# A change to a kernel

A Trainium2 kernel in raw Bass. Each change is traced through the code before it is run; then its result is given, and at the end why.

## The inputs

From the reference program:

~~~python
D_MODEL = 2048
BATCH = 1
SEQ = 256
DEPTH = 2
DEC_BATCH = 8
DEC_SEQ = 1
PAST_LEN = 2048
PAGE_SIZE = 128
HEAD_DIM = 128
BRANCH_W = D_MODEL // 4
N_HEADS = BRANCH_W // HEAD_DIM
N_BRANCH = 5
CONV_W = 4
CONV_DIM = 4 * BRANCH_W
CHUNK = 64
QBLOCK = 64
DSA_TOPK = 256
IDX_HEADS = 8
IDX_DIM = 64
LRU_C = 8.0
ROPE_THETA = 10000.0
N_MEM = 256
LN_EPS = 1e-5
NORM_EPS = 1e-6
DEEPNORM_ALPHA = (2 * DEPTH) ** 0.25
DEEPNORM_BETA = (8 * DEPTH) ** -0.25
IN_SPLITS = (CONV_DIM, BRANCH_W, N_HEADS, N_HEADS,
             BRANCH_W, BRANCH_W, BRANCH_W, BRANCH_W, IDX_HEADS * IDX_DIM, IDX_DIM, IDX_HEADS,
             BRANCH_W, BRANCH_W, BRANCH_W, BRANCH_W,
             BRANCH_W,
             BRANCH_W, BRANCH_W,
             N_BRANCH * D_MODEL)
N_IN = sum(IN_SPLITS)
kernel_name = 'hybrid_gdn_dsa_retnet_rglru_step'
~~~

The reference program's inputs, by name, type and shape:

~~~text
x_prompt: float32 [1, 256, 2048]
x_sample: float32 [8, 1, 2048]
cache_conv: float32 [2, 8, 3, 2048]
cache_dsa_k: float32 [2, 160, 128, 4, 128]
cache_dsa_v: float32 [2, 160, 128, 4, 128]
cache_dsa_idx_k: float32 [2, 160, 128, 64]
cache_mem_k: float32 [2, 8, 256, 4, 128]
cache_mem_v: float32 [2, 8, 256, 4, 128]
state_gdn: float32 [2, 8, 4, 128, 128]
state_ret: float32 [2, 8, 4, 128, 128]
state_lru: float32 [2, 8, 512]
page_table: int32 [8, 16]
mem_prompt: float32 [1, 256, 2048]
w_in: float32 [2, 2048, 19024]
conv_w: float32 [2, 4, 2048]
conv_b: float32 [2, 2048]
gdn_a_log: float32 [2, 4]
gdn_dt_bias: float32 [2, 4]
gdn_norm_w: float32 [2, 128]
lru_lambda: float32 [2, 512]
lru_w_r: float32 [2, 4, 128, 128]
lru_b_r: float32 [2, 512]
lru_w_i: float32 [2, 4, 128, 128]
lru_b_i: float32 [2, 512]
w_mem_kv: float32 [2, 2048, 1024]
w_branch: float32 [2, 5, 512, 2048]
w_out: float32 [2, 2048, 2048]
ln_g: float32 [2, 2048]
ln_b: float32 [2, 2048]
~~~

## The kernel

This version passes the check below. Parts that the changes do not touch are left out, as marked.

~~~python
import math
from contextlib import ExitStack
from itertools import islice
from collections import namedtuple
import numpy as np
import concourse.bass as bass
from concourse import mybir
ALU = mybir.AluOpType
ACT = mybir.ActivationFunctionType
AX = mybir.AxisListType
F32 = mybir.dt.float32
F32R = mybir.dt.float32r
U32 = mybir.dt.uint32
I32 = mybir.dt.int32
P = 128
# ... lines 16 to 18 left out
NH = 4
# ... lines 20 to 22 left out
NB = 8
T = NP + NB
NMEM = 256
# ... lines 26 to 28 left out
IH, ID = 8, 64
# ... lines 30 to 37 left out
CPS = W // P
SCALE = HD ** -0.5
WSCALE = (IH * ID) ** -0.5
ALPHA = (2 * DEPTH) ** 0.25
LN_EPS, NORM_EPS = 1e-5, 1e-6
BIG = 1e30
TAKEN = -2.0 ** 127
LRU_C = 8.0
GQ, GK, GV, LX, RQ, RK, RV, DQ, DK, DV, DZ, RZ, LZ, IQ, MQ, MZ, GZ = range(17)
COL = {GQ: 0, GK: 512, GV: 1024, LX: 1536, GZ: 2048, DQ: 2568, DK: 3080, DV: 3592, DZ: 4104, IQ: 4616,
       RQ: 5200, RK: 5712, RV: 6224, RZ: 6736, LZ: 7248, MQ: 7760, MZ: 8272}
COL_NARROW, COL_GATE = ((2560, 8), (5128, 72)), 8784
PLACE = {GQ: 0, GK: 1, GV: 2, RQ: 3, RK: 4, RV: 5, DQ: 6, DK: 7, DV: 8, DZ: 9, RZ: 10, LZ: 11, IQ: 12, MQ: 13, GZ: 13,
         MZ: 14, LX: 14}
# ... lines 52 to 57 stand in the diff
    chunks = []
    def project(*slots):
        chunks.extend(("in", s, m) for s in slots for m in range(CPS))
    def gates(n):
        chunks.extend(("gate", n, m) for m in range(KC))
    project(MQ)
    chunks.extend(("narrow", 0, m) for m in range(2))
    chunks.extend(("mem", 0, m) for m in range(2 * CPS))
    project(MZ, IQ, DQ, RQ, GQ, GK, GV, GZ, RK, RV)
    gates(0)
    project(LX, RZ, LZ, DK, DV, DZ)
    for n in range(1, len(BRANCH)):
# ... lines 70 to 72 left out
CHUNKS = plan()
# ... lines 74 to 84 left out
            n[s] += 1
            out.append((s, n[s]))
    return out
FREED = _freed()
MEMKV_READY, NARROW_READY = (FREED[FIRST_RESULT[max(i for i, x in enumerate(CHUNKS) if x[0] == kind)]][1]
                             for kind in ("mem", "narrow"))
def landed(p):
    return 16 * (p // NRING + 1)
def lo_count(p):
    return 2 * SPLIT_N[p // 2] + p % 2 + 1
def spent(p):
    return ("chunk_mm", products(p // 2)) if p % 2 else ("half_mm", p // 2 + 1)
# ... lines 97 to 103 stand in the diff
    at, parts = {}, []
    def add(name, a):
        a = np.asarray(a, np.float32)
        if a.shape[0] < P:
            a = np.concatenate([a, np.zeros((P - a.shape[0], a.shape[1]), np.float32)])
        at[name] = (sum(p.shape[1] for p in parts), a.shape[1])
        parts.append(a)
    i = np.arange(P)
    eye = np.eye(P)
    add("ident", eye)
    add("tri", i[:, None] <= i[None, :])
    add("ones", np.ones((P, P)))
    def rot(half, heads):
        m = np.zeros((P, P))
        for h in range(heads):
            for d in range(half):
                a, b = 2 * half * h + d, 2 * half * h + half + d
# ... lines 121 to 135 left out
    for dim in (HD, ID):
        half = dim // 2
        inv = (np.float32(10000.0) ** (-np.arange(half, dtype=np.float32) / np.float32(half))).astype(np.float32)
        ang = (pos[None, :] * inv[:, None]).astype(np.float32)
        reps = P // half
# ... lines 141 to 173 left out
def trunk(nc, a, o, at, fixed_w):
    n_pool = a.cache_dsa_k.shape[1]
    with ExitStack() as ctx:
        def sb(name, shape, dt=F32):
            return ctx.enter_context(nc.sbuf_tensor(name, shape, dt))
        TMP = 2112
# ... lines 180 to 185 left out
        work = sb("work", [P, TMP + PLACES * CPS * T])
# ... lines 187 to 198 left out
        mb = ctx.enter_context(nc.psum_tensor("mb", [P, 4, 512], F32))
        bb = ctx.enter_context(nc.psum_tensor("bb", [P, 4, 512], F32))
# ... lines 201 to 203 left out
        ident, ones = tb("ident"), tb("ones")
# ... lines 205 to 207 left out
        id8 = ident[0:NB, 0:NB]
        hbase = TMP
        def H(slot):
            b0 = hbase + PLACE[slot] * CPS * T
            return work[:, b0:b0 + CPS * T].rearrange("p (c n) -> p c n", n=T)
        def area(slot, off, n):
            b0 = hbase + PLACE[slot] * CPS * T + off
            return work[:, b0:b0 + n]
        tmpA = work[:, 0:CPS * T].rearrange("p (c n) -> p c n", n=T)
        tmpB = work[:, CPS * T:2 * CPS * T].rearrange("p (c n) -> p c n", n=T)
        tmps = [tmpA, tmpB]
        r1 = area(RK, 0, D)
        r2 = area(DQ, 0, W)
        memrow = area(GQ, 0, 2 * D).rearrange("p (t n) -> p t n", t=2)
        memT = area(DK, 0, KC * NMEM).rearrange("p (c n) -> p c n", n=NMEM)
        xrow = memrow
        pti = area(DK, 0, 1 + NB * NPG).bitcast(I32)
        xnew = area(GQ, 0, KC * T).rearrange("p (c n) -> p c n", n=T)
        yrow = area(RK, 0, 2 * D).rearrange("p (t n) -> p t n", t=2)
        ysrow = area(DV, 0, D)
# ... lines 228 to 230 left out
        def sm(n, parts=P):
            used[0] += n
            assert used[0] <= 1040
            return small[0:parts, used[0] - n:used[0]]
        abT = sm(T, NB)
        ikw = sm(T, 72)
        cols = sm(2, NB)
        negA = sm(1, NB)
        normw = sm(1)
        sp4 = sm(CPS)
        sn4 = sm(CPS)
        gbt = sm(32).rearrange("p (k t r) -> p k t r", k=2, t=2)
        gct = sm(2 * NH).rearrange("p (t h) -> p t h", t=2)
        ktl = sm(2 * NH).rearrange("p (t h) -> p t h", t=2)
        egb = sm(2 * IH * NB).rearrange("p (k h b) -> p k h b", k=2, h=IH)
# ... lines 246 to 252 stand in the diff
        ptf = sm(1)
        goff = sm(9)
        rowf = sm(16)
        kvprod = sm(NH * NB)
        nsel, nsc = sm(1, NB), sm(1, NB)
        sgn, kth, num, need, eoff, foff = (sm(1) for _ in range(6))
        hit, cnt, thr = sm(7), sm(7), sm(7)
        prefix, numU = sm(1).bitcast(U32), sm(1).bitcast(U32)
        n88 = sm(IH, NB)
        zT, spn, msk = (tmpA[0:NB, i_, :] for i_ in range(3))
        sln = spl = sm(CPS)
        spe, sle = spn, sln
        gate_mask, egs = msk[:, 0:128], msk[:, 128:144]
        def zarea(off, n, parts=P):
            return area(DK, off, n)[0:parts]
        def garea(off, n, parts=P):
            return area(GQ, off, n)[0:parts]
        def heads4(ap):
            return ap.rearrange("p (h x) -> p h x", h=NH)
        def prob(n):
            return heads4((zarea, garea)[n](0, NH * NP))
        def probT(n):
            return (zarea, garea)[n](1024, 1024).rearrange("p (s h q) -> p s h q", s=2, h=NH)
        relus = garea(0, IH * NP)
        pmask = garea(2048, 2 * NP).rearrange("p (t k) -> p t k", t=2)
        pscore = garea(2560, NP)
        vrow = work[:, 0:2 * W].rearrange("p (t n) -> p t n", t=2)
        ik = zarea(0, 2048).rearrange("p (i x) -> p i x", i=2)
        ikT, ikr = zarea(2048, 1024), zarea(3072, 1024)
        lw = zarea(4096, 2 * NB * IH, NB)
        qd = zarea(4224, IH * NB).rearrange("p (h b) -> p h b", h=IH)
        dt_all = zarea(0, 1536)
        dt0, dt1 = heads4(zarea(0, 1024)), heads4(zarea(1024, 512))
        amat = ymat = heads4(zarea(1536, W))
        atm, xinv, xinvT = (heads4(zarea(o_, W)) for o_ in (2048, 2560, 3072))
        bmat, btT = (heads4(zarea(o_, W)) for o_ in (3584, 4096))
        def tri_t(t):
            return heads4(zarea(4608, W) if t == 0 else stg[:, :])
        bv = work[:, 0:1024].rearrange("p (t n) -> p t n", t=2)
        kzA = work[:, 1024:2048].rearrange("p (t n) -> p t n", t=2)
        rt0, rt1 = heads4(garea(0, 1024)), heads4(garea(1024, 512))
        rv = garea(1536, 1024).rearrange("p (t n) -> p t n", t=2)
        kzC = work[:, 0:1024].rearrange("p (t n) -> p t n", t=2)
        def sbuf(n):
            return (zarea, garea)[n](0, 2048).rearrange("p (i b e) -> p i b e", i=2, b=NB)
        def vmask(n):
            return (zarea, garea)[n](2048, 1024, NB)
        def ktok(n):
            return work[0:NB, 0:W]
        def kq(n):
            return work[:, 512:576].rearrange("p (h b k) -> p h b k", h=NH, b=NB)
        def prod(n):
            return work[:, 576:608]
        def vnew(n):
            return work[:, 608:640].rearrange("p (h b) -> p h b", h=NH)
        qkb = work[:, 640:672].rearrange("p (h b) -> p h b", h=NH)
        s8 = [work[:, 672 + 8 * i_:680 + 8 * i_] for i_ in range(2)]
# ... lines 310 to 316 stand in the diff
        scs, ysc = memkv[:, 0:WIDE], memkv[:, WIDE:2 * WIDE]
        cmp = memkv[:, 2 * WIDE:9 * WIDE]
        above, equal, order, taken = (memkv[:, n * WIDE:(n + 1) * WIDE] for n in range(2, 6))
        earlier = memkv[:, 9 * WIDE:9 * WIDE + P]
        slotT = memkv[:, 9 * WIDE + P:9 * WIDE + 2 * P]
        together = memkv[:, 9 * WIDE + 2 * P:9 * WIDE + 3 * P]
        slotU = work[:, 0:P].bitcast(U32)
        hiloU = work[:, P:3 * P].bitcast(U32).rearrange("p (k n) -> p k n", k=2)
        hilo = work[:, 3 * P:5 * P].rearrange("p (k n) -> p k n", k=2)
        rowid, own = work[:, 5 * P:6 * P], work[:, 6 * P:7 * P]
        ids, idsT = work[:, 7 * P:7 * P + NPG], work[0:NPG, 8 * P:9 * P]
        own2 = work[:, 9 * P:11 * P]
        spread = work[0:NPG, 11 * P:13 * P].rearrange("p (t h x) -> p t h x", t=2, x=8)
        in_hi = garea(0, 2048).rearrange("p (g b x) -> p g b x", b=NB, g=NPG)
        in_lo = garea(2560, 2048).rearrange("p (b g x) -> p b g x", b=NB, g=NPG)
# ... lines 332 to 335 left out
        names = """tables x_in x_T x_ok pages_in pages_ok params_in mem_in param_T param_cols mem_T memT_ok half_mm chunk_mm stored
            small_a small_b small_c small_d small_e gt_mm gt_ok gc_mm dt_raw dt_ok tails tails_ok tail_out conv_done
            conv_act sq ss rs normed mean_mm rot_mm rot_ok ki_mm ki_ok qd_mm qd_ok new_mm new_ok ik_T ik_copied ik_mm
            ik_rel ik_sc sc_ok tk_ok tk_mm pidx_mm pidx_rel pidx_acc tok_mm tok_ok kk_mm kk_ok bt_mm bt_ok inv_T
            inv_at at_mm lvl_bt y_mm y_ok z_mm z_ok u_mm u_ok pt_mm pt_ok o_mm st_ok st_out kq_ok qk_mm qk_ok sk_mm
            vn_ok vt_mm vm_ok op_mm s_new s_out lw_in lru_mm lru_act lru_a lru_b lru_c lru_o lru_out h_mm h_rows
            lg_mm lg_ok ex_ok yc_ok hi_ok lo_ok xh_ok mh_ok ms_ok pr_ok pT_mm pT_ok ov_mm y_e qr_mm qr_ok qb_mm kv_used lt_mm lt_ok lx_ok lp_ok lpt_mm
            lpt_ok sv_mm sy_ok rows_ok rows_out rows_mm rows_copied tab_in gate_act merged_ok out_ok
            ln_sum ln_cen ln_sq ln_ss ln_rs ln_x y_out se_ok mean_ok memv_out lc_ok decays_in v_chain a_chain
            cp_out""".split()
        sem = namedtuple("Semaphores", names)(*[ctx.enter_context(nc.semaphore(n)) for n in names])
        by_name = dict(zip(names, sem))
        w_landed = [ctx.enter_context(nc.semaphore(f"w_landed{i}")) for i in range(NRING)]
        bw_landed = [ctx.enter_context(nc.semaphore(f"bw_landed{i}")) for i in range(2)]
# ... lines 350 to 356 stand in the diff
                n[0] += 1
                ins.then_inc(s, 1)
                eng.wait_ge(s, n[0])
            return link
        def clear_sems():
            nc.all_engine_barrier()
            nc.gpsimd.dma_reset()
            nc.all_engine_barrier()
            for i, s in enumerate(layer_sems):
                (nc.sync, nc.scalar, nc.tensor, nc.vector)[i % 4].sem_clear(s)
            nc.all_engine_barrier()
        with nc.Block() as block:
# ... lines 369 to 377 left out
            def _(pe):
                pe.wait_ge(sem.tables, 16)
                pe.wait_ge(sem.x_in, 32)
                for c in range(KC):
                    if c >= 4:
                        pe.wait_ge(sem.x_ok, c - 3)
                    for t in range(2):
                        pe.transpose(mb[:, c % 4, t * P:(t + 1) * P], xrow[:, t, c * P:(c + 1) * P], ident)
# ... lines 386 to 403 left out
        with nc.Fori(0, DEPTH) as l:
# ... lines 405 to 412 left out
            with nc.Block() as block:
                @block.sync
                def _(sp):
                    for i, (kind, x, m) in enumerate(CHUNKS):
                        if kind == "narrow":
                            c0, n = COL_NARROW[m]
                        else:
                            c0 = m * P + (COL[x] if kind == "in" else COL_GATE + BRANCH[x][0] * D if kind == "gate" else 0)
                            n = P
                        w = {"mem": w_mem, "out": w_out}.get(kind, w_in)
                        for h in range(2):
# ... lines 424 to 430 left out
                            sp.dma_start(ring[:, p % NRING, :, 0:n], w[:, h * HALF:(h + 1) * HALF, c0:c0 + n])\
                                .then_inc(w_landed[p % NRING], 16)
                        if i - 1 in GATE_N:
# ... lines 434 to 437 left out
                            sp.dma_start(bring[:, j % 2, :, :], w_branch[:, BRANCH[n][0], :, m * P:(m + 1) * P])\
                                .then_inc(bw_landed[j % 2], 16)
                @block.tensor
                def _(pe):
                    finished, planned = [0], [0]
                    def k_steps():
                        for i, (kind, x, m) in enumerate(CHUNKS):
# ... lines 445 to 449 left out
                            n = COL_NARROW[m][1] if kind == "narrow" else P
                            for q in range(KC):
                                first, last = q == 0, q == KC - 1
                                p, r = 2 * i + q // HALF, q % HALF
                                if r == 0:
                                    if kind == "mem":
                                        pe.wait_ge(w_landed[p % NRING], landed(p))
                                    else:
                                        pe.wait_ge(sem.lo_ok, lo_count(p))
                                if kind == "mem":
# ... lines 460 to 462 left out
                                    else:
                                        for t in range(2):
                                            mm = pe.matmul(bank[:, t * P:(t + 1) * P], memT[:, q, t * P:(t + 1) * P], w,
                                                           start=(first and t == 0), stop=last, skip_group_check=True)
                                else:
# ... lines 468 to 470 left out
                                    if kind == "out" and m == 0 and q % 4 == 0:
# ... lines 472 to 477 left out
                                if last:
                                    mm.then_inc(sem.chunk_mm, 1)
                                    finished[0] = i + (kind != "gate")
                                yield
                            if kind == "gate":
                                j = GATE_N[i]
                                pe.wait_ge(bw_landed[j % 2], 16 * (j // 2 + 1))
# ... lines 485 to 494 left out
                    def fill(n):
                        for _ in islice(weights, n):
                            pass
                    def stream(n=1):
                        planned[0] = len(CHUNKS) if n is None else planned[0] + n
                        while finished[0] < planned[0]:
                            fill(1)
                    def search():
# ... lines 503 to 520 left out
                        pe.transpose(bb[:, 1, 0:P], order[:, 0:PAGE], ident).then_inc(sem.tk_mm, 1)
# ... lines 522 to 527 left out
                    for c in range(KC):
                        pe.transpose(bb[:, 0, c * 31:(c + 1) * 31], r1[0:31, c * P:(c + 1) * P], ident[0:31, 0:31])
                    for c in range(CPS):
                        mm = pe.transpose(bb[:, 1, c * 11:(c + 1) * 11], r2[0:11, c * P:(c + 1) * P], ident[0:11, 0:11])
# ... lines 532 to 535 left out
                    for t in range(2):
                        for q in range(4):
# ... lines 538 to 540 left out
                            for c in range(4):
                                mm = pe.transpose(bb[:, n % 4, c * P:(c + 1) * P],
                                                  memrow[:, t, (4 * q + c) * P:(4 * q + c + 1) * P], ident)
# ... lines 544 to 547 left out
                    def to_rows(src, bank, cols_=(0, P)):
                        c0, c1 = cols_
                        for h in range(NH):
                            mm = pe.transpose(bb[0:c1 - c0, bank, h * P:(h + 1) * P], src[:, h, c0:c1], ident)
                        return mm
                    def attend(n, q, k, v):
                        for t in range(2):
# ... lines 555 to 562 left out
                            for s in range(2):
                                for h in range(NH):
                                    mm = pe.transpose(bb[:, 2 + s, h * P:(h + 1) * P],
                                                      prob(n)[:, h, s * P:(s + 1) * P], ident)
# ... lines 567 to 576 left out
                    def sample_attend(n, qslot):
# ... lines 578 to 580 left out
                        for b in range(NB):
                            if b >= 2:
                                pe.wait_ge(sem.kv_used, NB * n + b - 1)
# ... lines 584 to 587 left out
                        pe.wait_ge(sem.lx_ok, n + 1)
                        if n:
                            pe.matmul(bb[0:32, 2, 0:KS + 1], tb("rep_heads")[0:NB, :], maskrow, start=True, stop=True,
                                      skip_group_check=True)
                        for t in range(2):
                            mm = pe.matmul(bb[0:32, 2, t * P:(t + 1) * P], ls[:, 32 * t:32 * t + 32], ident,
                                           start=(n == 0), stop=True, skip_group_check=True)
                        if n:
                            mm = pe.matmul(bb[0:32, 2, KS:KS + 1], kvprod, ones[:, 0:1], start=False, stop=True,
                                           skip_group_check=True)
                        mm.then_inc(sem.lt_mm, 1)
                        stream(1)
                        pe.wait_ge(sem.lp_ok, n + 1)
                        for t in range(2):
                            mm = pe.transpose(bb[:, 3, 32 * t:32 * t + 32], lrow[:, t * P:(t + 1) * P], ident[0:32, 0:32])
                        if n:
                            mm = pe.matmul(bb[:, 3, 64:96], lrow[:, KS:KS + 1].to_broadcast([32, P]), ident[0:32, 0:32],
# ... lines 605 to 621 stand in the diff
                    stream(2)
                    attend(0, H(MQ), mkT, mvr)
                    pe.wait_ge(sem.stored, ready(MZ))
                    sample_attend(0, MQ)
                    stream(1)
                    pe.wait_ge(sem.small_e, 1)
                    for kind, src in enumerate((zT, abT)):
                        for t in range(2):
                            pe.transpose(bb[:, 0, (2 * kind + t) * 8:(2 * kind + t + 1) * 8],
                                         src[:, t * P:(t + 1) * P], id8)
                    mm = pe.matmul(bb[:, 1, 0:2 * IH * NB], ones[0:NB, :], gate_mask, start=True, stop=True)
                    mm.then_inc(sem.gt_mm, 1)
# ... lines 634 to 644 left out
                    for t in range(3):
                        m = P if t < 2 else NB
                        mm = pe.transpose(bb[0:m, 2, t * 72:(t + 1) * 72], ikw[0:72, t * P:t * P + m], ident[0:72, 0:72])
                    mm.then_inc(sem.ki_mm, 1)
                    stream(1)
                    for c in range(CPS):
                        for k, name in enumerate(("dup_lo", "dup_hi")):
                            j = 2 * c + k
                            pe.matmul(bb[:, 3, j * NB:(j + 1) * NB], tb(name), H(IQ)[:, c, NP:T], start=True, stop=True)
                    pe.wait_ge(sem.ki_ok, 1)
                    mm = pe.matmul(bb[:, 0, 0:P], lw, tb("blk_pages")[0:NB, :], start=True, stop=True)
                    mm.then_inc(sem.qd_mm, 1)
                    fill(4)
                    pe.wait_ge(sem.qd_ok, 1)
                    for j in range(IH):
                        mm = pe.matmul(bb[0:NB, 1, j * NB:(j + 1) * NB], qd[0:ID, j, :], KI[0:ID, NP:T], start=True, stop=True)
# ... lines 661 to 667 stand in the diff
                            mm = pe.transpose(bb[:, u // 4, (u % 4) * P:(u % 4 + 1) * P], ik[:, j % 2, u * P:(u + 1) * P], ident)
                        mm.then_inc(sem.ik_T, 1)
                        stream(1)
                        pe.wait_ge(sem.ik_copied, j + 1)
                        for u in range(2):
                            mm = pe.matmul(bb[:, 2 + u, :], Qblk[:, :], ikT[:, u * 512:(u + 1) * 512], start=True, stop=True)
                        mm.then_inc(sem.ik_mm, 1)
                        fill(6)
                        pe.wait_ge(sem.ik_rel, j + 1)
                        for u in range(8):
                            mm = pe.matmul(bb[:, 0, 2 * u:2 * u + 2], ikr[:, u * P:(u + 1) * P], tb("parity"), start=True, stop=True)
                        mm.then_inc(sem.ik_sc, 1)
# ... lines 680 to 693 left out
                    def tail(i, s):
# ... lines 695 to 697 left out
                        for c in range(CPS):
                            mm = pe.transpose(bb[0:11, 0, c * P:(c + 1) * P], H(s)[:, c, NP - 3:T], ident)
                        mm.then_inc(sem.tails, 1)
                    def ones_sum(n, src):
                        pe.wait_ge(sem.sq, n)
                        for c in range(CPS):
                            mm = pe.matmul(bb[:, c, 0:T], ones, src[:, c, :], start=True, stop=True)
# ... lines 705 to 748 left out
                    for t in range(2):
                        if t == 0:
                            fill(7)
                        pe.wait_ge(sem.kk_ok, t + 1)
                        for h in range(NH):
                            mm = pe.transpose(bb[:, 3, h * P:(h + 1) * P], tri_t(t)[:, h, :], ident)
                        mm.then_inc(sem.inv_T, 1)
                        fill(3)
# ... lines 757 to 759 left out
                        for h in range(NH):
                            mm = pe.transpose(bb[:, 3, h * P:(h + 1) * P], amat[:, h, :], ident)
                        mm.then_inc(sem.at_mm, 1)
                        stream(1)
                        for lv in range(6):
# ... lines 765 to 769 left out
                            fill(3)
# ... lines 771 to 775 left out
                            if lv in (0, 2):
                                fill(7)
# ... lines 778 to 782 left out
                        if t == 1:
# ... lines 784 to 787 left out
                            fill(5)
# ... lines 789 to 798 left out
                    def samples_step(n, kslot, qslot, vslot):
# ... lines 800 to 805 left out
                        for h in range(NH):
                            m = NH * n + h
                            pe.wait_ge(stin[h % 2], 16 * (m // 2 + 1))
# ... lines 809 to 814 left out
                            pe.transpose(bb[0:NB, 1, 0:P], vnew(n)[:, h, :], ident).then_inc(sem.vt_mm, 1)
                            fill(5)
# ... lines 817 to 831 left out
                    for n, s in enumerate((RQ, RK)):
                        rotate(1 + n, s, tb("rot128"))
                        pe.wait_ge(sem.rot_ok, 2 + n)
                    for t in range(2):
                        to_rows(H(RV), t, (t * P, (t + 1) * P))
                        mm = to_rows(H(RK), 2 + t, (t * P, (t + 1) * P))
# ... lines 838 to 840 left out
                    inner_scores(1, H(RK), H(RQ))
# ... lines 842 to 844 left out
                    samples_step(1, RK, RQ, RV)
# ... lines 846 to 855 left out
                    pe.wait_ge(sem.lw_in, 32)
# ... lines 857 to 866 left out
                    for h in range(NH):
                        mm = pe.transpose(bb[0:NB + 1, 0, h * P:(h + 1) * P], H(LX)[:, h, NP - 1:T], ident)
# ... lines 869 to 883 left out
                    for t in range(3):
                        m = P if t < 2 else NB
                        mm = pe.transpose(bb[0:m, 0, t * ID:(t + 1) * ID], KI[0:ID, t * P:t * P + m], ident[0:ID, 0:ID])
                    mm.then_inc(sem.rows_mm, 1)
                    fill(10)
# ... lines 889 to 907 left out
                    fill(6)
                    pe.wait_ge(sem.tk_ok, COUNTED + 2)
                    pe.transpose(bb[0:NPG, 1, 0:P], ids, ident).then_inc(sem.tk_mm, 1)
                    fill(4)
# ... lines 912 to 930 left out
                def _(act):
# ... lines 932 to 935 left out
                    def split_to(i, h=1):
                        while coming[0] <= min(2 * i + h, 2 * len(CHUNKS) - 1):
                            p = coming[0]
                            coming[0] = next(left, 2 * len(CHUNKS))
                            kind, _, m = CHUNKS[p // 2]
                            s = lo_count(p) - 1
                            n = COL_NARROW[m][1] if kind == "narrow" else P
                            act.wait_ge(w_landed[p % NRING], landed(p))
# ... lines 944 to 951 left out
                    def stream(n=1):
                        for i in islice(chunks, n):
                            (kind, x, m), g = CHUNKS[i], FIRST_RESULT[i]
                            if kind == "out" and m == 0:
# ... lines 956 to 960 left out
                            if kind == "out":
                                continue
                            act.wait_ge(sem.chunk_mm, g + 1)
                            src = mb[:, g % 4, :]
                            if kind == "gate":
                                if GATE_N[i]:
                                    act.wait_ge(sem.merged_ok, GATE_N[i])
                                act.activation(gbuf[:, :], src[:, 0:T], ACT.Sigmoid).then_inc(sem.gate_act, 1)
                            elif kind == "mem":
                                if m < CPS:
                                    dst, src = mkT[:, m, :], src[:, 0:NMEM]
                                else:
                                    dst = mvr[:, :, (m - CPS) * P:(m - CPS + 1) * P]
                                    src = src[:, 0:2 * P].rearrange("p (t n) -> p t n", t=2)
                                act.activation(dst, src, ACT.Copy).then_inc(sem.stored, 1)
                            elif kind == "narrow":
                                dst = ikw[0:72, :] if m else abT
                                act.activation(dst, src[0:COL_NARROW[m][1], 0:T], ACT.Copy).then_inc(sem.stored, 1)
                            else:
                                if (x, m) == (RZ, 0):
                                    act.wait_ge(sem.s_out, 16 * NH)
                                act.activation(H(x)[:, m, :], src[:, 0:T],
# ... lines 983 to 1046 left out
                    def squares(n, src):
                        act.activation(tmpA, src, ACT.Square).then_inc(sem.sq, 1)
# ... lines 1049 to 1143 left out
                def _(dve):
# ... lines 1145 to 1152 left out
                    def split_to(i, h=1):
                        while coming[0] <= min(2 * i + h, 2 * len(CHUNKS) - 1):
                            p = coming[0]
                            coming[0] = next(left, 2 * len(CHUNKS))
                            kind, _, m = CHUNKS[p // 2]
                            s = lo_count(p) - 1
                            n = COL_NARROW[m][1] if kind == "narrow" else P
# ... lines 1160 to 1165 left out
                    def stream(n=1):
                        for i in islice(chunks, n):
                            (kind, x, m), g = CHUNKS[i], FIRST_RESULT[i]
                            if kind == "gate" and x == LAST and m < 4:
                                c = slice(4 * m, 4 * m + 4)
                                v(dve.tensor_tensor(xnew[:, c, :], xsplit[:, 0, c, :], xsplit[:, 1, c, :], ALU.add))
                            if kind == "out" and m == 0:
# ... lines 1173 to 1178 left out
                            if kind == "gate":
# ... lines 1180 to 1187 left out
                            elif kind == "out":
# ... lines 1189 to 1296 left out
                            dve.wait_ge(sem.ov_mm, 2 * n + t + 1)
                            c = slice(t * P, (t + 1) * P)
                            if n == 0:
                                dve.tensor_copy(H(MQ)[:, :, c], heads4(bb[:, 0, :])).then_inc(sem.y_e, 1)
                            else:
                                dve.tensor_tensor(H(DZ)[:, :, c], H(DZ)[:, :, c], heads4(bb[:, 0, :]), ALU.mult).then_inc(sem.y_e, 1)
                            stream(1)
                    def sample_attend(n):
                        w = KS + n
                        dve.wait_ge(sem.qr_mm, n + 1)
                        if n:
                            v(dve.tensor_tensor(kvprod.rearrange("p (b h) -> p h b", b=NB), H(DK)[:, :, NP:T], H(DQ)[:, :, NP:T], ALU.mult))
                        dve.tensor_copy(qrow, bb[0:NB, 0, :]).then_inc(sem.qr_ok, 1)
# ... lines 1310 to 1318 stand in the diff
                            mm = dve.tensor_reduce(ls.rearrange("p (t b h) -> p t b h", t=2, b=NB)[:, :, b, :], prodK, AX.X, ALU.add)
                            if b < NB - 1:
                                v(mm)
                            else:
# ... lines 1323 to 1328 stand in the diff
                        stream(1)
                        dve.wait_ge(sem.se_ok, n + 1)
# ... lines 1331 to 1346 stand in the diff
                        dve.wait_ge(sem.sy_ok, n + 1)
                    attend(0)
                    dve.wait_ge(sem.stored, ready(MZ))
                    sample_attend(0)
                    dve.wait_ge(sem.stored, NARROW_READY)
                    lam = qT[:, :, 0]
                    v(dve.tensor_scalar(zT, abT, cols[:, 0:1], None, ALU.add))
                    v(dve.scalar_tensor_tensor(spn, zT, -1.0, zT, ALU.mult, ALU.max))
                    dve.scalar_tensor_tensor(sln, lam, -1.0, lam, ALU.mult, ALU.max).then_inc(sem.small_a, 1)
                    dve.wait_ge(sem.small_b, 1)
                    v(dve.scalar_tensor_tensor(zT, zT, 0.0, spn, ALU.max, ALU.add))
                    v(dve.tensor_scalar(negA, negA, -1.0, None, ALU.mult))
# ... lines 1359 to 1400 left out
                    for k in range(2):
                        half = slice(ID * k, ID * (k + 1))
                        v(dve.tensor_copy(Qblk[half, 64 * k:64 * k + 64].rearrange("p (b h) -> p h b", b=NB),
                                          bb[half, 3, 0:64].rearrange("p (h b) -> p h b", h=IH)))
# ... lines 1405 to 1431 left out
                    def conv(i, s):
# ... lines 1433 to 1436 left out
                        elif i < 3:
# ... lines 1438 to 1494 left out
                    for t in range(2):
# ... lines 1496 to 1500 left out
                        v(dve.tensor_tensor(xinv, bh(ident), xinv, ALU.subtract))
# ... lines 1502 to 1504 left out
                        v(dve.tensor_tensor(xinvT, bh(ident), xinvT, ALU.subtract))
# ... lines 1506 to 1534 left out
                    def samples_step(n, kslot, qslot, vslot):
# ... lines 1536 to 1545 left out
                        for h in range(NH):
# ... lines 1547 to 1561 left out
                            dve.wait_ge(stin[h % 2], 16 * (m // 2 + 1))
# ... lines 1563 to 1583 left out
                    rotate(2, RK, HD, SCALE)
# ... lines 1585 to 1593 left out
                    dve.wait_ge(sem.decays_in, 16)
# ... lines 1595 to 1603 left out
                    samples_step(1, RK, RQ, RV)
# ... lines 1605 to 1688 left out
                    v(dve.tensor_copy(spread, ident[0:NPG, 0:NPG].rearrange("p (t x) -> p t x", t=2).unsqueeze(2).to_broadcast([NPG, 2, NPG, 8])))
# ... lines 1690 to 1722 left out
                    for q in range(KC):
                        dve.wait_ge(sem.xh_ok, q + 1)
                        dve.scalar_tensor_tensor(hi(xsplit[:, 1, q, :]), xnew[:, q, :], pT[:, q, 6:7], xsplit[:, 0, q, :],
                                                 ALU.add, ALU.subtract).then_inc(sem.x_ok, 1)
                    dve.tensor_scalar(lcount, lcount, 1.0, None, ALU.add).then_inc(sem.lc_ok, 1)
                @block.gpsimd
                def _(pool):
                    def flat(ap):
                        return at_l(ap).rearrange("b t h d -> (b t) (h d)")
                    outs = []
                    def put(dst, src, s):
                        pool.dma_start(dst, src).then_inc(s, 16)
# ... lines 1735 to 1759 stand in the diff
                    pool.wait_ge(sem.stored, MEMKV_READY)
                    put(flat(o.p_mem_v).rearrange("(t p) n -> p t n", p=P), mvr, sem.memv_out)
                    kv_loads(0, at_l(a.cache_mem_k), at_l(a.cache_mem_v))
                    pool.wait_ge(sem.y_e, 2)
                    pool.wait_ge(sem.pages_ok, 1)
                    ikp = a.cache_dsa_idx_k.rearrange("l g (j t) d -> (l g j) (t d)", j=8)
                    for j in range(8):
                        if j >= 2:
                            pool.wait_ge(sem.ik_T, j - 1)
                        pool.indirect_dma_start(ik[:, j % 2, :], None, ikp, bass.IndirectOffsetOnAxis(ap=pagesU[:, j:j + 1], axis=0))\
                            .then_inc(gath[j % 2], 16)
                    def tail(i, s):
                        pool.wait_ge(sem.tails_ok, i + 1)
                        c = slice(s * W, (s + 1) * W)
                        put(at_l(o.p_conv).rearrange("b j n -> (b j) n")[:, c], stg[0:3, :], sem.tail_out)
                        put(at_l(o.s_conv)[:, 2, c], stg[3:11, :], sem.tail_out)
                    for i, s in enumerate((GQ, GK, GV)):
                        tail(i, s)
                    put(at_l(o.s_conv)[:, 0:2, :], at_l(a.cache_conv)[:, 1:3, :], sem.cp_out)
                    pool.wait_ge(sem.z_ok, 12)
                    pool.dma_start(tabs[:, :], a.decays).then_inc(sem.decays_in, 16)
                    def states(n, src, pdst, dst):
                        pool.wait_ge(sem.st_ok, n + 1)
                        put(at_l(pdst).rearrange("b h d e -> d (b h) e"), heads4(stg[:, :]), sem.st_out)
                        s_in, s_to = (at_l(x).rearrange("b h d e -> d h b e") for x in (src, dst))
                        for h in range(2):
                            pool.dma_start(sbuf(n)[:, h, :, :], s_in[:, h, :, :]).then_inc(stin[h], 16)
                        for h in range(NH):
# ... lines 1788 to 1790 left out
                            if h + 2 < NH:
                                pool.wait_ge(sem.s_out, 16 * (m + 1))
                                pool.dma_start(sbuf(n)[:, h % 2, :, :], s_in[:, h + 2, :, :]).then_inc(stin[h % 2], 16)
                    states(0, a.state_gdn, o.p_gdn, o.s_gdn)
                    pool.wait_ge(sem.pt_ok, 2)
                    for i, w in enumerate((a.lru_w_r, a.lru_w_i)):
                        pool.dma_start(lruw[:, i, :, :], at_l(w).rearrange("h i j -> i h j")).then_inc(sem.lw_in, 16)
# ... lines 1798 to 1803 left out
                        pool.wait_ge(sem.rows_copied, 3 + j)
                        pd, sd = (o.p_dsa_k, o.s_dsa_k) if j < 3 else (o.p_dsa_v, o.s_dsa_v)
                        t = j % 3
                        if t < 2:
                            put(flat(pd)[t * P:(t + 1) * P, :], stg[:, :] if j < 3 else vrow[:, t, :], sem.rows_out)
                        else:
                            put(flat(sd), stg[0:NB, :], sem.rows_out)
                    pool.wait_ge(sem.rows_copied, 9)
                    for t in range(2):
                        put(at_l(o.p_dsa_ik).rearrange("b t d -> (b t) d")[t * P:(t + 1) * P, :], stg[:, t * ID:(t + 1) * ID], sem.rows_out)
                    put(at_l(o.s_dsa_ik).rearrange("b t d -> (b t) d"), stg[0:NB, 2 * ID:3 * ID], sem.rows_out)
                    pool.wait_ge(sem.rows_ok, 1)
                    kv_loads(1, a.cache_dsa_k.rearrange("l g t h d -> (l g t) (h d)"), a.cache_dsa_v.rearrange("l g t h d -> (l g t) (h d)"))
# ... lines 1817 to 1824 stand in the diff
            @block.tensor
            def _(pe):
                n = 0
                pe.wait_ge(sem.x_in, 1)
                for t in range(3):
                    m = P if t < 2 else NB
                    for q in range(4):
                        if n >= 4:
                            pe.wait_ge(sem.x_ok, n - 3)
                        for c in range(4):
                            mm = pe.transpose(mb[0:m, n % 4, c * P:(c + 1) * P], xnew[:, 4 * q + c, t * P:t * P + m], ident)
                        mm.then_inc(sem.x_T, 1)
# ... lines 1837 to 1864 left out
def kernel(**inputs):
# ... lines 1866 to 1873 left out
    for name in _INS + list(consts):
        x = _np.ascontiguousarray(consts[name] if name in consts else inputs[name])
        arrays[f"in_{name}_dram"] = x
        ins[name] = nc.dram_tensor(f"in_{name}_dram", x.shape, _mybir.dt.from_np(x.dtype), kind="ExternalInput").ap()
    outs = {}
    for name, shape in _OUTS:
        outs[name] = nc.dram_tensor(f"out_{name}_dram", shape, _mybir.dt.float32, kind="ExternalOutput").ap()
# ... lines 1881 to 1883 left out
~~~

## The check

Each version is built for the chip and then run in the instruction-level simulator with its race detector on. The run must end, and the outputs must be finite and agree with the reference within bounds. A version can fail by a data race, a semaphore race, a deadlock, NaN or inf, wrong values, a read of memory that it has not written, or a refusal by the build. The simulator fills memory that was never written with NaN and refuses most reads of bytes that still belong to an earlier tile.

## Change 1, to the kernel above

~~~diff
--- before.py
+++ after.py
@@ -52,6 +52,7 @@
 PLACES = 1 + max(PLACE.values())
 HALF = KC // 2
 NRING = 4
+NKV = 4
 BRANCH = [(4, MZ), (0, GZ), (2, RZ), (3, LZ), (1, DZ)]
 LAST = len(BRANCH) - 1
 def plan():
@@ -97,7 +98,10 @@
 def products(i):
     return FIRST_RESULT[i] + 1
 def kv_count(n, i):
-    return 16 * (i // 2 + 1) if n == 0 else 16 * NB + 32 * (i // 2 + 1)
+    g = 4 if i % NKV >= 2 else 0
+    return 16 * (i // NKV + 1) if n == 0 else 16 * (4 + g) + 32 * (i // NKV + 1)
+def gath_count(j):
+    return 16 * (4 + j // 2 + 1)
 def ready(slot):
     return FREED[FIRST_RESULT[CHUNKS.index(("in", slot, CPS - 1))]][1]
 def tables():
@@ -246,7 +250,7 @@
         wtok = sm(2 * IH).rearrange("p (t h) -> p t h", t=2)
         wts = sm(IH, NB)
         ls = sm(64)
-        pts = sm(96)
+        pts = sm(32)
         nmx = sm(NH)
         rsm = sm(NH)
         lcount = sm(1)
@@ -310,7 +314,13 @@
         lruw = tabs[:, :].rearrange("p (i h j) -> p i h j", i=2, h=NH)
         def lru(i_):
             return H(i_) if i_ < 3 else tmpA
-        kvb = garea(0, 2048).rearrange("p (i t n) -> p i t n", i=2, t=2)
+        def kvb(n, b):
+            i, half = b % NKV // 2, b % 2
+            return (garea(0, 2048), (zarea(2048, 2048), area(RK, 0, 2048))[n])[i][:, 1024 * half:1024 * (half + 1)]\
+                .rearrange("p (t n) -> p t n", t=2)
+        pdiag = work[:, 0:528].rearrange("p (t b x) -> p t b x", t=2, x=33)
+        pcols = work[:, 0:528].rearrange("p (t x) -> p t x", t=2)
+        headrows = work[:, 544:672]
         prodK = work[:, 0:1024].rearrange("p (t h d) -> p t h d", t=2, h=NH)
         qrow, lrow = work[0:NB, 1056:1568], work[0:32, 1568:1568 + KS + 1]
         maskrow = garea(2048, KS + 1, NB)
@@ -350,7 +360,8 @@
         gath = [ctx.enter_context(nc.semaphore(f"gathered{i}")) for i in range(2)]
         stin = [ctx.enter_context(nc.semaphore(f"state_in{i}")) for i in range(2)]
         kv_in = [ctx.enter_context(nc.semaphore(f"kv_in{i}")) for i in range(2)]
-        layer_sems = kv_in + list(sem) + w_landed + bw_landed + gath + stin
+        kv_in += gath
+        layer_sems = kv_in[0:2] + list(sem) + w_landed + bw_landed + gath + stin
         def chain(eng, s):
             n = [0]
             def link(ins):
@@ -605,17 +616,20 @@
                                            start=True, stop=True)
                         mm.then_inc(sem.lpt_mm, 1)
                         stream(1)
-                        pe.wait_ge(sem.lpt_ok, n + 1)
+                        pe.wait_ge(sem.lpt_ok, 2 * n + 1)
                         for b in range(NB):
-                            pe.wait_ge(kv_in[b % 2], kv_count(n, NB + b))
-                            for h in range(NH):
-                                j = b * NH + h
-                                for t in range(2):
-                                    mm = pe.matmul(bb[:, 0, j:j + 1], kvb[:, b % 2, t, h * P:(h + 1) * P],
-                                                   pts[:, 32 * t + j:32 * t + j + 1], start=(t == 0), stop=(t == 1))
+                            pe.wait_ge(kv_in[b % NKV], kv_count(n, NB + b))
+                            for t in range(2):
+                                for h in range(NH):
+                                    mm = pe.matmul(bb[32 * h:32 * h + 32, 0, 0:P], pcols[:, t, 32 * b:32 * b + 32],
+                                                   kvb(n, b)[:, t, h * P:(h + 1) * P], start=(b + t == 0), stop=(b + t == NB),
+                                                   skip_group_check=True)
                             mm.then_inc(sem.sv_mm, 1)
                             if b == 3 or (n and b % 2):
                                 stream(1)
+                        pe.wait_ge(sem.lpt_ok, 2 * n + 2)
+                        pe.transpose(bb[:, 1, 0:P], headrows, ident).then_inc(sem.sv_mm, 1)
+                        fill(5)
                         pe.wait_ge(sem.sy_ok, n + 1)
                     for t in range(2):
                         to_rows(mkT, t, (t * P, (t + 1) * P)).then_inc(sem.rows_mm, 1)
@@ -661,7 +675,7 @@
                     mm.then_inc(sem.new_mm, 1)
                     stream(1)
                     for j in range(8):
-                        pe.wait_ge(gath[j % 2], 16 * (j // 2 + 1))
+                        pe.wait_ge(gath[j % 2], gath_count(j))
                         if j == 0:
                             pe.wait_ge(sem.new_ok, 1)
                         for u in range(8):
@@ -1310,9 +1324,9 @@
                         stream(1)
                         for b in range(NB):
                             dve.wait_ge(sem.qb_mm, NB * n + b + 1)
-                            dve.wait_ge(kv_in[b % 2], kv_count(n, b))
+                            dve.wait_ge(kv_in[b % NKV], kv_count(n, b))
                             for t in range(2):
-                                mm = dve.tensor_tensor(prodK[:, t, :, :].rearrange("p h d -> p (h d)"), kvb[:, b % 2, t, :],
+                                mm = dve.tensor_tensor(prodK[:, t, :, :].rearrange("p h d -> p (h d)"), kvb(n, b)[:, t, :],
                                                        bb[:, b % 2, :], ALU.mult)
                             mm.then_inc(sem.kv_used, 1)
                             dve.wait_ge(sem.kv_used, NB * n + b + 1)
@@ -1323,6 +1337,8 @@
                                 mm.then_inc(sem.lx_ok, 1)
                             if b % 4 == 3 or (n and b == 5):
                                 stream(1)
+                        dve.wait_ge(sem.lx_ok, n + 1)
+                        v(dve.memset(work[:, 0:528], 0.0))
                         dve.wait_ge(sem.lt_mm, n + 1)
                         v(dve.tensor_scalar(lrow[:, 0:w], bb[0:32, 2, 0:w], SCALE, None, ALU.mult))
                         dve.tensor_reduce(nmx[0:32, 0:1], lrow[:, 0:w], AX.X, ALU.max, negate=True).then_inc(sem.lt_ok, 1)
@@ -1331,16 +1347,21 @@
                         v(dve.reciprocal(rsm[0:32, 0:1], rsm[0:32, 0:1]))
                         dve.tensor_scalar(lrow[:, 0:w], lrow[:, 0:w], rsm[0:32, 0:1], None, ALU.mult).then_inc(sem.lp_ok, 1)
                         dve.wait_ge(sem.lpt_mm, n + 1)
-                        dve.tensor_copy(pts[:, 0:64 + 32 * n], bb[:, 3, 0:64 + 32 * n]).then_inc(sem.lpt_ok, 1)
-                        dve.wait_ge(sem.lpt_ok, n + 1)
+                        if n:
+                            v(dve.tensor_copy(pts, bb[:, 3, 64:96]))
+                        dve.tensor_copy(pdiag[:, :, :, 0:32:NB], bb[:, 3, 0:64].rearrange("p (t b h) -> p t b h", t=2, b=NB))\
+                            .then_inc(sem.lpt_ok, 1)
                         stream(2 + 3 * n)
-                        dve.wait_ge(sem.sv_mm, NB * (n + 1))
-                        ov = bb[:, 0, 0:32].rearrange("p (b h) -> p h b", b=NB)
+                        dve.wait_ge(sem.sv_mm, (NB + 1) * n + NB)
+                        dve.wait_ge(sem.lpt_ok, 2 * n + 1)
+                        dve.tensor_copy(headrows, bb[:, 0, 0:P]).then_inc(sem.lpt_ok, 1)
+                        dve.wait_ge(sem.sv_mm, (NB + 1) * (n + 1))
+                        ov = bb[:, 1, 0:160].rearrange("p (h x) -> p h x", h=NH)[:, :, 0:NB]
                         if n == 0:
                             v(dve.tensor_tensor(H(MZ)[:, :, 0:NP], H(MZ)[:, :, 0:NP], H(MQ)[:, :, 0:NP], ALU.mult))
                             dve.tensor_tensor(H(MZ)[:, :, NP:T], H(MZ)[:, :, NP:T], ov, ALU.mult).then_inc(sem.sy_ok, 1)
                         else:
-                            pn = pts[:, 64:96].rearrange("p (b h) -> p h b", b=NB)
+                            pn = pts.rearrange("p (b h) -> p h b", b=NB)
                             v(dve.tensor_tensor(pn, pn, H(DV)[:, :, NP:T], ALU.mult))
                             v(dve.tensor_tensor(pn, pn, ov, ALU.add))
                             dve.tensor_tensor(H(DZ)[:, :, NP:T], H(DZ)[:, :, NP:T], pn, ALU.mult).then_inc(sem.sy_ok, 1)
@@ -1735,25 +1756,25 @@
                     def kv_loads(n, k_src, v_src):
                         for kind, src in enumerate((k_src, v_src)):
                             for b in range(NB):
-                                if kind == 0 and b < 2:
+                                if kind == 0 and b < NKV:
                                     if n:
                                         pool.wait_ge(sem.y_e, 4)
                                     else:
                                         pool.wait_ge(sem.memT_ok, 8)
                                 elif kind == 0:
-                                    pool.wait_ge(sem.kv_used, NB * n + b - 1)
-                                elif b < 2:
-                                    pool.wait_ge(sem.kv_used, NB * n + NB - 1 + b)
+                                    pool.wait_ge(sem.kv_used, NB * n + b - NKV + 1)
+                                elif b < NKV:
+                                    pool.wait_ge(sem.kv_used, NB * n + NB - NKV + 1 + b)
                                 else:
-                                    pool.wait_ge(sem.sv_mm, NB * n + b - 1)
+                                    pool.wait_ge(sem.sv_mm, (NB + 1) * n + b - NKV + 1)
                                 if n == 0:
-                                    pool.dma_start(kvb[:, b % 2, :, :], src[b].rearrange("(t p) h d -> p t (h d)", p=P))\
-                                        .then_inc(kv_in[b % 2], 16)
+                                    pool.dma_start(kvb(n, b), src[b].rearrange("(t p) h d -> p t (h d)", p=P))\
+                                        .then_inc(kv_in[b % NKV], 16)
                                 else:
                                     for t in range(2):
-                                        pool.indirect_dma_start(kvb[:, b % 2, t, :], None, src,
+                                        pool.indirect_dma_start(kvb(n, b)[:, t, :], None, src,
                                                                 bass.IndirectOffsetOnAxis(ap=rowsU[:, t, b:b + 1], axis=0))\
-                                            .then_inc(kv_in[b % 2], 16)
+                                            .then_inc(kv_in[b % NKV], 16)
                     for t in range(2):
                         pool.wait_ge(sem.rows_copied, t + 1)
                         put(flat(o.p_mem_k)[t * P:(t + 1) * P, :], stg[:, :], sem.rows_out)
@@ -1817,8 +1838,8 @@
                     for s, n in ((sem.rows_out, 32 + 16 * 9), (sem.memv_out, 16), (sem.tail_out, 128), (sem.cp_out, 16),
                                  (sem.st_out, 32), (sem.s_out, 128), (sem.lru_out, 32)):
                         pool.wait_ge(s, n)
-                    for s, n in ((gath[0], 64), (gath[1], 64), (sem.lw_in, 32), (sem.decays_in, 16),
-                                 (stin[0], 64), (stin[1], 64), (kv_in[0], kv_count(1, 14)), (kv_in[1], kv_count(1, 15))):
+                    for s, n in ((sem.lw_in, 32), (sem.decays_in, 16),
+                                 (stin[0], 64), (stin[1], 64), *((kv_in[b % NKV], kv_count(1, NB + b)) for b in range(NKV, NB))):
                         pool.wait_ge(s, n)
             clear_sems()
         with nc.Block() as block:
~~~

### Trace

1. Hunks in order.
   - `NKV = 4` is new. `kv_count` now uses `i // NKV` and an offset `g`. `gath_count(j)` is new.
   - `pts` shrinks from 96 to 32 columns.
   - `kvb` becomes a function over `garea(0, 2048)` and either `zarea(2048, 2048)` (n=0) or `area(RK, 0, 2048)` (n=1). `pdiag`, `pcols` and `headrows` are new views of `work`.
   - `kv_in += gath`, so kv slots 2 and 3 count on the two gather semaphores. `layer_sems` takes `kv_in[0:2]`.
   - PE: the V product is rebuilt as four column tiles in `bb` bank 0, then a transpose into bank 1. `lpt_ok` counts two per n and `sv_mm` nine. A `fill(5)` is added.
   - PE gather waits use `gath_count(j)`.
   - DVE: K product from `kvb(n, b)`, a memset of `work[:, 0:528]`, a strided copy into `pdiag`, the `headrows` copy, and a new `ov`.
   - Pool: `kv_loads` four deep; final waits changed.

2. Is the probability layout right? `pdiag` has 2\*8\*33 = 528 columns, and `0:32:NB` picks x = 0, 8, 16, 24. Probability (t,b,h) sits at 264t + 33b + 8h = 264t + 32b + (b + 8h). The slice `pcols[:, t, 32*b:32*b+32]` therefore holds column b + 8h. For b=0 these are 0, 8, 16, 24; for b=3: 3, 11, 19, 27; for b=7: 7, 15, 23, 31. Entries of another b' stay in block b', because b'+24 <= 31. The last slice ends at 256 < 264. Everything else is zero from the memset.

3. The product: output rows 32h..32h+31 take row 32h + 8h' + b for V head h. The wanted one is h'=h, row 40h + b. After `pe.transpose(bb[:, 1, 0:P], headrows, ident)`, `ov` takes stride 40, first 8: columns 0-7, 40-47, 80-87, 120-127, all inside 128 written columns. The shape [P, 4, 8] matches `H(MZ)[:, :, NP:T]` and `pn`. Values are right.

4. Accumulation: `start=(b + t == 0)` is true only at b=0,t=0, once per h; stop only at b=7,t=1. Each h writes its own 32-partition quadrant. The Trainium skill's PSUM page says `first_mm` clears the bank only on quadrants written, so head 1's start leaves head 0's bits alone. Column tiles may share a bank. M=32 at starts 0/32/64/96 is a legal tile position.

5. New `work` accesses. `prodK` covers 0:1024, and its last reader is the reduce that increments `lx_ok`. DVE waits `lx_ok >= n+1` before `memset(work[:, 0:528], 0.0)`, which is chained by `v`. `qrow` starts at 1056 and is not touched. `headrows` 544:672 lies outside 0:528. The later `zT` writes come after `sy_ok`, which follows PE's last `sv_mm`. Closed.

6. `lpt_ok`: n=0 gives 1 (pdiag) and 2 (headrows); n=1 gives 3 and 4. PE waits 2n+1 = 1, 3 and 2n+2 = 2, 4. `sv_mm`: n=0 gives 8 products and then 9; n=1 reaches 17 and 18. DVE waits (9n+8) = 8, 17 and 9, 18. Bank 0 is read only after all eight product increments, and bank 1 is read after the transpose. PE's increment 9 precedes `fill(5)`, so DVE never waits on that fill. Whether the weight split runs far enough ahead for five steps rests on omitted lines; fills of 7 and 10 stand elsewhere, which does not prove this one.

7. kv slot reuse, n=0. K b=4 waits `kv_used >= 1`, so K 0 is consumed; K 7 waits 4. V 0 waits `kv_used >= 5`, meaning K 4 is consumed; V 3 waits 8. V 4 waits `sv_mm >= 1`, V 6 waits 3, V 7 waits 4. For n=1, V 4 waits 9+1 = 10, which is product 0 of that round. Within the kv stream, each slot's predecessor has landed before the next load on its semaphore.

8. Memory of the second slots. `zarea(2048, 2048)` overlaps `memT` chunks 8-15, but Pool waits `stored >= MEMKV_READY` first, and that closes the mem reads. `prob(0)` and `probT(0)` occupy zarea 0:2048, disjoint. `ikT` at zarea 2048 is written after the gathers are transposed, past `sample_attend(0)` on PE. For n=1, RK and most of RV are overwritten after `y_e >= 4`; H(RK)'s printed uses in `samples_step(1, ...)` come earlier. `in_lo`, garea 2560:4608, overlaps RK's first 384 columns (RK starts at 4224); its last reader is not shown, with `rows_ok` standing before the loads.

9. Counts on the shared semaphores. In n=0, slot 2 carries K2, K6, V2, V6: totals 16, 32, 48, 64. `kv_count(0, 14)` = 16\*(3+1) = 64. Gathers j=0,2,4,6 then bring 80, 96, 112, 128, agreeing with `gath_count`. n=1 starts at 128: `16 * (4 + 4) + 32 * (i // 4 + 1)` gives 160 up to 256. Slots 0 and 1 go 64 to 192. The final waits match these totals. The totals are consistent only if contributions arrive in that order.

10. Does anything hold gather j=0 until V6 has landed? Pool issues V6 after `sv_mm >= 3` and V7 after `sv_mm >= 4`. Next it meets `pool.wait_ge(sem.y_e, 2)` and `pool.wait_ge(sem.pages_ok, 1)`, then issues j=0 with no `ik_T` wait, since `if j >= 2` excludes it. `y_e` reached 2 in `attend(0)`, before this sample phase. The producer of `pages_ok` is not printed; nothing shown ties it to V6. `sv_mm >= 4` proves only that products 0-3 finished.

11. Followed to PE. At b=6 it runs `pe.wait_ge(kv_in[2], 64)`. The semaphore is at 48 from K2, K6, V2. V6 adds sixteen separate ones, one per engine, and gather 0 adds sixteen ones to the same `gath[0]`. The DMA page warns that two DMAs in flight sharing a semaphore can satisfy a wait before the first has fully landed, and that DMAs on one queue do not complete in order. With 10 from V6 and 6 from gather 0, the count is 64 and PE reads `kvb(0, 6)` partly stale. Slot 3 does the same with V7 and gather 1, whose issue follows V7 even more closely. Previously the gathers had semaphores of their own.

12. Could a later wait cover it? Gather j=2 does wait for `ik_T`, emitted after `sample_attend(0)`, so only j=0 and j=1 are exposed. Between the issue of V7 and gather 1 stands no wait on `kv_in[3]` or on `sv_mm` 7 or 8. The hole stays open.

13. Weighing: the layout, PSUM groups, slot reuse and handshakes hold. The gathers share `gath[0]`/`gath[1]` with V6 and V7 still in flight, so waits for 64 can be met by different increments. The data race on `kvb` is its consequence, and the semaphore fault is met first. The remaining doubt is the unprinted producer of `pages_ok`. The forecast is a semaphore race.

Verdict before the run: it fails with a semaphore race (chance of passing: 13 in 100).

### Result

The version failed with a semaphore race.

~~~text
SemaphoreRace: PE (I-4515) waits for semaphore $250 gathered0 >= 64, which can be met by Pool (I-17537) (incremented it to 64) and also by Pool (I-17544) (incremented it to 80): on hardware the wait may pass after either.
~~~

## Trying a fix

Step 11 found it. PE I-4515 is the wait for `kv_in[2]`, named gathered0, >= 64; Pool I-17537 is V6, reaching 64, and I-17544 is gather 0, reaching 80. Pool needs `sv_mm >= NB` first, since product 7 follows both waits; that also protects V7 from gather 1.

~~~diff
--- before.py
+++ after.py
@@ -1784,4 +1784,5 @@
                     pool.wait_ge(sem.y_e, 2)
                     pool.wait_ge(sem.pages_ok, 1)
+                    pool.wait_ge(sem.sv_mm, NB)
                     ikp = a.cache_dsa_idx_k.rearrange("l g (j t) d -> (l g j) (t d)", j=8)
                     for j in range(8):
~~~

The eighth `sv_mm` increment follows PE's waits for 64 on both shared semaphores, so gathers 0 and 1 now start after them. No total changes. All V loads are issued before Pool blocks, and the products need no gather, so no cycle appears. The gathers' later waits on `ik_T` remain sufficient. The doubts left are the unprinted readers of RK's place and the weight split behind `fill(5)`, which this first fault could have hidden. Chance of passing: 80 in 100.

The patched version passed the check.

The run confirms that this order ends the semaphore race and uncovers no second fault; the patched version was not run on a chip. The patch cures the fault for both shared slots. It gives up the overlap of gathers 0 and 1 with the last products, and holds gather 0 at least one product longer than needed: `sv_mm` at 7 already follows PE's wait on slot 2. By the code, a wait for 7 + j on `sv_mm`, inside the loop for j below 2, would also do (not run).

## Why change 1 failed

An increment that a wait does not count is safe when it is ordered after the wait, or after the increments that the wait counted. The message shows that the first gather had neither order, and the Trainium skill's DMA page agrees that DMAs in flight on one semaphore can fill a wait between them. Before the change, kv loads and gathers had separate semaphores. A chip could let PE read partly stale `kvb(0, 6)` (not run).

The trace in hindsight. Recounted: step 11, built on steps 9 and 10, decided it, and it holds. Step 10 rested on the unprinted producer of `pages_ok`; the message settles that it does not order gather 0 behind V6. Steps 6 and 8 left open the `fill(5)` supply and the last reader of `in_lo`. The patched version keeps both places, so the simulator objects to neither. The slot 3 hole from step 11 is closed by the same added wait.

To carry over. When a second DMA stream is put on a semaphore that an earlier stream used, check at the handover that the issuing queue waits, before its first new increment, for the earlier stream's full count or for a signal given after a wait for that count has passed; matching totals do not show this.
